# A change to a kernel

A Trainium2 kernel in raw Bass. Each change is traced through the code before it is run; then its result is given, and at the end why.

## The inputs

From the reference program:

~~~python
D_MODEL = 1024
BATCH = 1
SEQ = 2048
DEPTH = 2
DEC_BATCH = 8
DEC_SEQ = 4
PAST_LEN = 2048
PAGE_SIZE = 128
N_AB = (DEPTH + 1) // 2
N_C = DEPTH // 2
EPS = 1e-6
NEG_INF = -1e30
CHUNK = 64
A_HEADS = 8
A_KV_HEADS = 2
A_HEAD_DIM = 64
A_ROPE_DIM = A_HEAD_DIM // 4
ROPE_THETA = 500000.0
IDX_HEADS = 4
IDX_DIM = 64
IDX_ROPE_DIM = IDX_DIM // 4
TOPK_MAX = 256
Q_BLOCK = 128
A_WIDTH = A_HEADS * A_HEAD_DIM
A_KV_WIDTH = A_KV_HEADS * A_HEAD_DIM
IDX_Q_WIDTH = IDX_HEADS * IDX_DIM
B_HEADS = 4
B_QK_DIM = 64
B_V_DIM = 128
B_QK_WIDTH = B_HEADS * B_QK_DIM
B_WIDTH = B_HEADS * B_V_DIM
RET_THETA = 10000.0
C_QK_HEADS = 4
C_V_HEADS = 8
C_QK_DIM = 128
C_V_DIM = 128
C_QK_WIDTH = C_QK_HEADS * C_QK_DIM
C_WIDTH = C_V_HEADS * C_V_DIM
CONV_W = 4
C_CONV_DIM = 2 * C_QK_WIDTH + C_WIDTH
AB_SIZES = (A_WIDTH, A_KV_WIDTH, A_KV_WIDTH, IDX_Q_WIDTH, IDX_DIM, IDX_HEADS, A_WIDTH,
            B_QK_WIDTH, B_QK_WIDTH, B_WIDTH, B_WIDTH)
AB_IN = sum(AB_SIZES)
C_IN = sum(C_SIZES)
def setup_inputs(seed: int = 0) -> dict:
    key = jax.random.key(seed)
    ks = iter(jax.random.split(key, 24))
    def nrm(shape, scale):
        return scale * jax.random.normal(next(ks), shape, F32)
    n_pages = PAST_LEN // PAGE_SIZE
    n_pool = (DEC_BATCH * n_pages * 5) // 4
    page_table = jax.random.permutation(next(ks), n_pool)[:DEC_BATCH * n_pages]
    page_table = page_table.reshape(DEC_BATCH, n_pages).astype(jnp.int32)
    a_log = jnp.log(jax.random.uniform(next(ks), (N_C, C_V_HEADS), F32, 1.0, 16.0))
    dt = jnp.exp(jax.random.uniform(next(ks), (N_C, C_V_HEADS), F32, math.log(1e-3), math.log(1e-1)))
    dt_bias = dt + jnp.log(-jnp.expm1(-dt))
    return {
        'x_prompt': nrm((BATCH, SEQ, D_MODEL), 1.0),
        'x_sample': nrm((DEC_BATCH, DEC_SEQ, D_MODEL), 1.0),
        'cache_k': nrm((N_AB, n_pool, PAGE_SIZE, A_KV_HEADS, A_HEAD_DIM), 1.0),
        'cache_v': nrm((N_AB, n_pool, PAGE_SIZE, A_KV_HEADS, A_HEAD_DIM), 1.0),
        'cache_kidx': nrm((N_AB, n_pool, PAGE_SIZE, IDX_DIM), 1.0),
        'state_ret': nrm((N_AB, DEC_BATCH, B_HEADS, B_QK_DIM, B_V_DIM), 0.3),
        'state_gdn': nrm((N_C, DEC_BATCH, C_V_HEADS, C_QK_DIM, C_V_DIM), 0.1),
        'state_conv': nrm((N_C, DEC_BATCH, CONV_W - 1, C_CONV_DIM), 1.0),
        'page_table': page_table,
        'norm_w': 1.0 + nrm((DEPTH, D_MODEL), 0.02),
        'w_in_ab': nrm((N_AB, D_MODEL, AB_IN), D_MODEL ** -0.5),
        'w_out_ab': nrm((N_AB, AB_OUT, D_MODEL), AB_OUT ** -0.5),
        'gn_ret': 1.0 + nrm((N_AB, B_WIDTH), 0.02),
        'w_in_c': nrm((N_C, D_MODEL, C_IN), D_MODEL ** -0.5),
        'conv_w': nrm((N_C, CONV_W, C_CONV_DIM), CONV_W ** -0.5),
        'a_log': a_log,
        'dt_bias': dt_bias,
        'gdn_norm': 1.0 + nrm((N_C, C_V_DIM), 0.02),
        'w_out_c': nrm((N_C, C_WIDTH, D_MODEL), C_WIDTH ** -0.5),
        'final_norm': 1.0 + nrm((D_MODEL,), 0.02),
    }
def setup_inputs(seed=0):
    import zlib
    import numpy as np
    out = dict(_drawn_inputs(seed))
    spreads = {}
    factors = {'gn_ret': 5.357,
     'gdn_norm': 21.254,
     'final_norm': 8.0,
     'cache_k': 3.282,
     'cache_kidx': 2.733}
    for name, (base, spread) in spreads.items():
        noise = np.random.default_rng([zlib.crc32(name.encode()), seed]).standard_normal(out[name].shape)
        drawn = base * np.exp(spread * noise) if base else spread * noise
        out[name] = __import__('jax').numpy.asarray(drawn.astype(out[name].dtype))
    for name, factor in factors.items():
        out[name] = (out[name] * factor).astype(out[name].dtype)
    return out
~~~

## The kernel

This version passes the check below. Parts that the changes do not touch are left out, as marked.

~~~python
import concourse.bass as bass
from concourse import mybir
from contextlib import ExitStack
import numpy as np
FP = mybir.dt.float32
BF = mybir.dt.bfloat16
I32 = mybir.dt.int32
ALU = mybir.AluOpType
ACT = mybir.ActivationFunctionType
AX = mybir.AxisListType.X
ds = bass.ds
P = 128
D = 1024
KD = D // P
SEQ, DB, DT = 2048, 8, 4
NT = SEQ // P
# ... lines 17 to 21 left out
TOPK = 256
EPS = 1e-6
BIG = 1e30
FAR = 2.0 ** 100
# ... lines 26 to 40 left out
SKEYS = PAST + DT
# ... lines 42 to 45 left out
def constants():
# ... lines 47 to 79 left out
    out["kside"] = np.tile((np.arange(NT) + 1.0) * P - 2 * TOPK + 0.5, (P, 1)).astype(f)
# ... lines 81 to 88 left out
    def link(ins=None):
        n[0] += 1
        if ins is None:
            eng.sem_inc(sem, 1)
        else:
            ins.then_inc(sem, 1)
        eng.wait_ge(sem, n[0])
# ... lines 96 to 318 left out
TWO_H = 6
# ... lines 320 to 322 left out
def mixers_order():
    steps = []
    def add(place, engine, name, *which):
        steps.append((place, engine, name, which))
    for n in range(-4, NT):
# ... lines 328 to 340 left out
            add(b + 13.5, "act", "copy_k", f)
            add(b + 14, "act", "copy_b", f)
            add(b + 14, "act", "tanh", f)
            add(b + 32, "pool", "qdecay", f)
            add(b + 18, "pe", "ret_scores", f)
            add(b + 18.5, "pe", "ret_state", f)
            add(b + 21, "dve", "ret_mask", f)
            add(b + 24, "dve", "gates", f)
            add(b + 23, "pe", "ret_out", f)
            add(b + 25, "dve", "ret_update", f)
            add(b + 23.5, "act", "ret_copy", f)
            add(b + 29, "dve", "gn_mean", f)
            add(b + 33, "pool", "gn_centre", f)
            add(b + 41.5, "dve", "gn_square", f)
            add(b + 39, "pool", "gn_gate", f)
            add(b + (70 if f <= FILL + 1 else 42), "sp", "store_yb", f)
            if f >= 2:
                units = [(c, j) for c in range(len(widths(f))) for j in range(2)]
                for k, (c, j) in enumerate(units):
                    p = b + 30 + 50.0 * k / len(units)
                    add(p - 2, "pe", "index", f, c, j)
                    add(p + 1, "act", "relu", f, c, j)
                    add(p + 4, "dve", "weigh", f, c, j)
                add(b + 89, "dve", "bounds", f)
        g = n + 4
        if g <= NT:
            if g:
                add(b - (60 if g <= TWO_H else 5), "sp", "load_h", g)
            for k in range(16):
                add(b + 8 + 5.5 * k + 1, "pe", "project", g, k // 4, k % 4)
                if g or k >= 4:
                    add(b + 8 + 5.5 * k - 21, "sp", "load_w", g, k // 4, k % 4)
            for k in range(4):
                add(b + 8 + 5.5 * (4 * k + 3) + 4, "act", "keep_b", g, k)
        if g == NT:
            add(b + 100, "sp", "store_b", g)
            add(b + 150, "sp", "store_ret")
        s = n + 2
        if 2 <= s < NT:
            for k in range(STEPS // 2):
                search_step(add, b + 5 + 7.0 * k, s, k)
        s = n + 1
# ... lines 383 to 391 stand in the diff
        if t >= 0:
            k = len(widths(t))
            for r in range(4):
                q = b + 20.0 * r
                for c in range(k):
                    add(q + 20.0 * c / k + 1, "pe", "scores", t, r, c)
                    add(q + 20.0 * (c + 0.7) / k, "dve", "masked", t, r, c)
                add(q + 20, "dve", "maxima", t, r)
                add(q + 21.5, "act", "exp", t, r)
                d = 8.0 / k
                for c in range(k):
                    for a in range(2):
                        p = q + 23 + d * (2 * c + a)
                        add(p, "pe", "turn_p", t, r, a, c)
                        add(p + 3.3, "act", "copy_p", t, r, a, c)
                    add(p + 1.2 * d + 2.4, "pe", "times_v", t, r, c)
            add(b + 86, "dve", "inverse", t)
            add(b + 86, "pool", "gate_a", t)
            add(b + 103.5, "act", "copy_o", t)
            add(b + 107.2, "pe", "turn_o", t)
            add(b + 110, "dve", "out_a", t)
            add(b + 104, "sp", "store_ya", t)
    sample_steps(add)
    out_steps(add)
    steps.sort(key=lambda s: s[0])
    order, nth, count = {}, {}, {}
    for _, engine, name, which in steps:
        order.setdefault(engine, []).append((name, which))
        count[name] = count.get(name, 0) + 1
        nth[(name,) + which] = count[name]
    return order, nth
def sample_steps(add):
    add(-380, "sp", "s_load")
    add(-317, "pool", "s_rope")
    add(-316.5, "pool", "s_select")
    add(-316, "pe", "s_turn")
    add(-315, "dve", "s_spread")
    for c in range(SCH):
        p = -310 + 16.0 * c
        if c < SCH - 1:
            add(p - 9 if c < 2 else p - 12, "sp", "s_stage", c)
            for i in range(HB):
# ... lines 434 to 470 left out
def layer0_mixers(nc, io, S, both):
    ctx = ExitStack()
    with ctx:
# ... lines 474 to 483 left out
        isc = sb("isc", [P, 3, SKEYS])
        sm = sb("sm", [P, 4, SEQ])
        mb = sb("mb", [P, 2, SEQ], BF)
        band, above = sb("band", [P, SKEYS], BF), sb("above", [P, SKEYS], BF)
        overm, signs = sb("overm", [P, SEQ], BF), sb("signs_out", [P, SKEYS], BF)
# ... lines 489 to 501 left out
        ph, hi_c, lo_c, cgt, need, side = [fin[:, i:i + 1] for i in range(6)]
# ... lines 503 to 507 left out
        def o_w(c, n):
            if c < 4:
                return wb[:, c, n, :]
            place = (ikT[:, :], isc[:, 1, :])[c // 2 - 2]
            return place[:, (c % 2) * D + n * CH:(c % 2) * D + (n + 1) * CH]
        s_row = isc[0:SR, 1, :]
# ... lines 514 to 541 left out
        def nth(name, *which):
            return after(NTH[(name,) + which])
# ... lines 544 to 556 left out
        def _(pe):
# ... lines 558 to 656 left out
            def scores(t, r, c):
# ... lines 658 to 663 left out
                bank, last = score_banks(t, u), score_before(t, u)
                if bank is PX and last < unit("scores", NT - 3, 0, 0):
# ... lines 666 to 668 left out
                for a in range(2):
                    half = slice(a * HD, (a + 1) * HD)
                    if u >= 1:
                        pe.wait_ge(S["masked"], after(2 * last + 1 + a))
# ... lines 673 to 779 left out
        def _(act):
# ... lines 781 to 812 left out
            def count_signs(s, k):
                W = (s + 1) * P
# ... lines 815 to 820 left out
                act.activation(signs[:, 0:W], isc[:, s % 3, 0:W], ACT.Sign, bias=mid[:, s % 3:s % 3 + 1], scale=1.0,
# ... lines 822 to 882 left out
                elif name == "copy_k":
                    copy_k(*which)
                elif name == "copy_b":
                    copy_b(*which)
                elif name == "tanh":
                    tanh(*which)
                elif name == "relu":
                    rectify(*which)
                elif name == "signs":
                    count_signs(*which)
                elif name == "side":
                    take_side(*which)
                elif name == "move":
                    move_middle(*which)
                elif name == "ret_copy":
                    ret_copy(*which)
                elif name == "keep_b":
                    keep_b(*which)
                elif name == "exp":
                    exponents(*which)
                elif name == "copy_o":
                    copy_o(*which)
                elif name == "o_copy":
                    o_copy(*which)
                elif name == "s_copy":
                    s_copy(*which)
                elif name == "s_relu":
                    s_rectify(*which)
                else:
                    copy_p(*which)
        @block.vector
        def _(dve):
            link, fresh = link_in(dve, S["dve_link"])
            def weigh(f, c, j):
                u, w = unit("weigh", f, c, j), COLS[f][c]
                dst = isc[:, f % 3, c * CH:c * CH + w]
                wt = [iwc[:, f % 2, 2 * j + a:2 * j + a + 1] for a in range(2)]
                buf = [relu[:, 2 * (u % 2) + a, 0:w] for a in range(2)]
                dve.wait_ge(S["relu_done"], nth("relu", f, c, j))
                if j == 0:
                    if (f, c) == (4, 0):
# ... lines 924 to 930 stand in the diff
                    link(dve.scalar_tensor_tensor(dst, buf[0], wt[0], dst, ALU.mult, ALU.add))
                dve.scalar_tensor_tensor(dst, buf[1], wt[1], dst, ALU.mult, ALU.add).then_inc(S["weighed"], 1)
            def bounds(f):
                k, W = f % 3, (f + 1) * P
                lo, hi, rng = [lohi[:, k, i:i + 1] for i in range(3)]
                m = mid[:, k:k + 1]
                dve.wait_ge(S["weighed"], nth("weigh", f, LAST[f], 1))
                dve.tensor_reduce(lo, isc[:, k, 0:W], AX, ALU.min)
                link(dve.tensor_reduce(hi, isc[:, k, 0:W], AX, ALU.max))
                tail = isc[:, k, f * P:W]
                dve.tensor_tensor(tail, tail, cmask[:, :], ALU.add)
                dve.tensor_scalar(lo, lo, 0.0, None, ALU.min)
                link(dve.tensor_scalar(hi, hi, 0.0, 1e-20, ALU.max, ALU.add))
                if f % 2 == 0:
                    link(dve.tensor_tensor(rng, hi, lo, ALU.subtract))
                    link(dve.tensor_scalar(halves[:, k, :], pow2[:, :], rng, None, ALU.mult))
                    dve.tensor_tensor(m, lo, halves[:, k, 0:1], ALU.add).then_inc(S["bounded"], 1)
                else:
                    link(dve.tensor_tensor(rng, lo, hi, ALU.subtract))
                    link(dve.tensor_scalar(halves[:, k, :], pow2[:, :], rng, None, ALU.mult))
                    dve.tensor_tensor(m, halves[:, k, 0:1], lo, ALU.subtract).then_inc(S["bounded"], 1)
            def count(s, n):
                k, W = s % 3, (s + 1) * P
                m, above_it = mid[:, k:k + 1], cnt[:, k:k + 1]
                if n == 0:
                    dve.wait_ge(S["bounded"], nth("bounds", s))
                else:
# ... lines 958 to 964 stand in the diff
                   .then_inc(S["counted"], 1)
# ... lines 966 to 972 stand in the diff
                    link(dve.tensor_tensor(lo_c, m, w, ALU.subtract))
                else:
                    dve.wait_ge(S["moved"], nth("move", s, STEPS - 1))
                    dve.tensor_scalar(hi_c, m, w, -1.0, ALU.add, ALU.mult)
                    link(dve.tensor_scalar(lo_c, m, w, -1.0, ALU.subtract, ALU.mult))
                if s >= 3:
                    dve.wait_ge(S["over_ready"], nth("over_mask", s - 1))
# ... lines 980 to 995 stand in the diff
                if u == 0:
# ... lines 997 to 1003 stand in the diff
                    dve.wait_ge(S["p_turned"], nth("turn_p", *PAIRS[p], 1, c))
                for a in range(2):
                    dve.wait_ge(S["scores_ps"], after(2 * u + a + 1))
                    dve.tensor_tensor_reduce(sm[:, 2 * (r % 2) + a, c * CH:c * CH + w],
                                             score_banks(t, u)[a][:, 0:w],
                                             mb[:, t % 2, c * CH:c * CH + w], 1.0, -3e38, ALU.add, ALU.max,
                                             mxc[:, r % 2, a, c:c + 1]).then_inc(S["masked"], 1)
            def maxima(t, r):
                out = negm[:, t % 2, 2 * r:2 * r + 2]
                dve.wait_ge(S["masked"], after(2 * unit("masked", t, r, LAST[t]) + 2))
                if LAST[t] == 0:
                    dve.tensor_scalar(out, mxc[:, r % 2, :, 0], -HD ** -0.5, None, ALU.mult).then_inc(S["max_ready"], 1)
                else:
                    link(dve.tensor_reduce(vmax[:, :], mxc[:, r % 2, :, 0:LAST[t] + 1], AX, ALU.max))
                    dve.tensor_scalar(out, vmax[:, :], -HD ** -0.5, None, ALU.mult).then_inc(S["max_ready"], 1)
            def inverse(t):
                dve.wait_ge(S["exp_done"], after(8 * t + 8))
                if t:
                    dve.wait_ge(S["a_gated"], nth("gate_a", t - 1))
                link(dve.tensor_scalar(rinv[:, :], rsum[:, t % 2, :], 2.0, None, ALU.mult))
                dve.reciprocal(rinv[:, :], rinv[:, :]).then_inc(S["inverted"], 1)
            def out_a(t):
                dve.wait_ge(S["o_turned"], nth("turn_o", t))
                dve.wait_ge(S["a_gated"], nth("gate_a", t))
                dve.wait_ge(S["ya_stored"], after(16 * t))
                dve.tensor_tensor(ya[:, :].rearrange("p (a r d) -> p r a d", a=2, d=HD),
                                  PO[:, :].rearrange("p (r a d) -> p r a d", a=2, d=HD),
                                  ga[:, t % 4, :].rearrange("p (a r d) -> p r a d", a=2, d=HD), ALU.mult)\
                   .then_inc(S["a_out"], 1)
            def s_spread():
                dve.wait_ge(S["s_turned"], after(1))
                dve.wait_ge(S["s_c_loaded"], after(16 * 7))
                src = PS[1][:, 0:P].rearrange("p (r t) -> p r t", t=SR).unsqueeze(1).to_broadcast([P, HB, 4, SR])
                dve.tensor_tensor(s_qm.rearrange("p b (r t) -> p b r t", t=SR), src,
                                  s_hm.unsqueeze(2).to_broadcast([P, HB, 4, SR]), ALU.mult)\
                   .then_inc(S["s_spread_done"], 1)
                for a in range(2):
                    lo = a * HD
                    src = PS[1][lo:lo + HD, 4 * SR:5 * SR].rearrange("p (i a t) -> p a i t", i=HB, a=2)[:, a]
                    ins = dve.tensor_copy(s_tail[lo:lo + HD], src)
                ins.then_inc(S["s_spread_done"], 1)
# ... lines 1045 to 1054 left out
            def s_bounds():
# ... lines 1056 to 1062 left out
                link(dve.tensor_tensor(s_rng, s_hi, s_lo, ALU.subtract))
                link(dve.tensor_scalar(s_halves, pow2[0:SR, :], s_rng, None, ALU.mult))
                link(dve.tensor_tensor(s_mid, s_lo, s_halves[:, 0:1], ALU.add))
            def s_count(n):
                link(dve.tensor_scalar(band[0:SR, :], s_row, s_mid, 0.0, ALU.is_gt, ALU.add, accum_out=s_cnt))
                link(dve.tensor_scalar(ph[0:SR], s_cnt, TOPK - 0.5, s_halves[:, n:n + 1], ALU.is_ge, ALU.mult))
                link(dve.scalar_tensor_tensor(s_mid, ph[0:SR], s_halves[:, n + 1:n + 2], s_mid, ALU.subtract, ALU.add))
            def s_rank(k):
                w = s_halves[:, STEPS - 3:STEPS - 2]
                over, tie, more, need_s = above[0:SR, :], signs[0:SR, :], cgt[0:SR], need[0:SR]
                if k == 0:
                    link(dve.tensor_tensor(hi_c[0:SR], s_mid, w, ALU.add))
                    link(dve.tensor_tensor(lo_c[0:SR], s_mid, w, ALU.subtract))
                    link(dve.tensor_scalar(over, s_row, hi_c[0:SR], 0.0, ALU.is_gt, ALU.add, accum_out=more))
                    link(dve.tensor_scalar(need_s, more, -1.0, float(TOPK), ALU.mult, ALU.add))
                elif k == 1:
                    link(dve.scalar_tensor_tensor(tie, s_row, lo_c[0:SR], over, ALU.is_gt, ALU.subtract))
                elif k == 2:
                    link(dve.tensor_tensor_scan(s_row, tie, tie, 0.0, ALU.add, ALU.bypass))
                else:
                    link(dve.scalar_tensor_tensor(tie, s_row, need_s, tie, ALU.is_le, ALU.mult))
                    link(dve.tensor_tensor(tie, tie, over, ALU.add))
                    dve.tensor_scalar(s_row, tie, BIG, -BIG, ALU.mult, ALU.add).then_inc(S["s_mask_ready"], 1)
            def ret_mask(f):
                dve.wait_ge(S["ret_state_ps"], nth("ret_state", f))
                for a in range(2):
                    cols = slice(2 * a * P, 2 * (a + 1) * P)
                    ins = dve.tensor_tensor(attm[:, cols], PX[a][:, 0:2 * P], rmask[:, cols], ALU.mult)
                ins.then_inc(S["ret_masked"], 1)
            def gates(f):
                dve.wait_ge(S["tanh_done"], nth("tanh", f))
                dve.scalar_tensor_tensor(ga[:, f % 4, :], ga[:, f % 4, :], 1.0, prb[:, C_ZA - AW:C_ZA + 512 - AW],
                                         ALU.add, ALU.mult)
                dve.scalar_tensor_tensor(tgb[:, :], tgb[:, :], 1.0, prb[:, C_ZB - AW:C_ZB + 512 - AW],
                                         ALU.add, ALU.mult).then_inc(S["gates_ready"], 1)
            def ret_update(f):
                dve.wait_ge(S["ret_out_ps"], nth("ret_out", f))
                if f:
                    dve.wait_ge(S["ret_updated"], nth("ret_update", f - 1))
                else:
                    dve.wait_ge(S["zeroed"], after(1))
                for j in range(2):
                    ins = dve.scalar_tensor_tensor(rst[:, j, :], rst[:, j, :], cdec2[:, j:j + 1],
                                                   PX[1][:, 2 * P + j * RV:2 * P + (j + 1) * RV],
                                                   ALU.mult, ALU.add)
                ins.then_inc(S["ret_updated"], 1)
            def gn_mean(f):
                dve.wait_ge(S["ret_copied"], nth("ret_copy", f))
                dve.tensor_reduce(gsum[:, :], gx[:, :].rearrange("p (h d) -> p h d", d=RV), AX, ALU.add)\
                   .then_inc(S["gn_summed"], 1)
            def gn_square(f):
                dve.wait_ge(S["gn_centred"], nth("gn_centre", f))
                dve.tensor_reduce(gsq[:, :], gq[:, :].rearrange("p (h d) -> p h d", d=RV), AX, ALU.add)\
                   .then_inc(S["gn_squared"], 1)
            def o_add(T, n):
                dve.wait_ge(S["o_x_loaded"], after(16 * (T + 1)))
                dve.wait_ge(S["o1_stored"], after(16 * T))
                dve.wait_ge(S["o1_ps"], after(2 * T + n + 1))
                dve.tensor_tensor(o_y1[:, n * CH:(n + 1) * CH], o_x[:, n * CH:(n + 1) * CH], PB[:, :], ALU.add)\
                   .then_inc(S["o1_ready"], 1)
            for name, which in ORDER["dve"]:
                if name == "weigh":
                    weigh(*which)
                elif name == "bounds":
                    bounds(*which)
                elif name == "count":
# ... lines 1129 to 1136 stand in the diff
                    maxima(*which)
                elif name == "inverse":
                    inverse(*which)
                elif name == "out_a":
                    out_a(*which)
                elif name == "ret_mask":
                    ret_mask(*which)
                elif name == "gates":
                    gates(*which)
                elif name == "ret_update":
                    ret_update(*which)
                elif name == "gn_mean":
                    gn_mean(*which)
                elif name == "s_spread":
                    s_spread()
                elif name == "s_copy":
                    s_copy(*which)
                elif name == "s_score":
                    s_score(*which)
                elif name == "s_bounds":
                    s_bounds()
                elif name == "s_count":
                    s_count(*which)
                elif name == "s_rank":
                    s_rank(*which)
                elif name == "o_add":
                    o_add(*which)
                else:
                    gn_square(*which)
        @block.gpsimd
        def _(pool):
            link, fresh = link_in(pool, S["pool_link"])
            def rope(f):
                if f:
                    pool.wait_ge(S["a_loaded"], after(48 * f))
                pool.wait_ge(S["b_kept"], nth("keep_b", f, 0))
                if f:
                    pool.wait_ge(S["roped"], nth("rope", f - 1))
                x17 = pra[:, 0:17 * HD].rearrange("p (h d) -> p h d", d=HD)
                ta = rt_a[:, 0:272].rearrange("p (h d) -> p h d", d=16)
                tb = rt_b[:, 0:272].rearrange("p (h d) -> p h d", d=16)
                cos, sin = ropea[:, 0], ropea[:, 1]
# ... lines 1179 to 1189 left out
                link(pool.tensor_tensor(ub[:, :, 32:64], x8[:, :, 0:32], row(1, 32, 64), ALU.mult))
                pool.tensor_tensor(x8, ua, ub, ALU.add).then_inc(S["roped"], 1)
            def values(f):
                if f >= 4:
                    pool.wait_ge(S["weighed"], nth("weigh", f - 2, LAST[f - 2], 1))
                if f == NT // 2:
                    pool.wait_ge(S["projected"], nth("project", TWO_H - 1, 3, 3))
                pool.tensor_copy(iwc[:, f % 2, :], pra[:, C_IW:C_IW + 4]).then_inc(S["iw_kept"], 1)
                pool.tensor_copy(vst[:, f, :], pra[:, C_VA:C_VA + P]).then_inc(S["values_kept"], 1)
            def kdecay(f):
                pool.wait_ge(S["roped"], nth("rope", f))
                if f:
                    pool.wait_ge(S["ret_state_ps"], nth("ret_state", f - 1))
                pool.tensor_tensor(kd[:, :].rearrange("p (h d) -> p h d", d=HD),
                                   prb[:, C_KB - AW:C_KB + 256 - AW].rearrange("p (h d) -> p h d", d=HD),
                                   kdec[:, :].unsqueeze(2).to_broadcast([P, RH, HD]), ALU.mult)\
                    .then_inc(S["kdecayed"], 1)
            def qdecay(f):
                pool.wait_ge(S["b_copied"], nth("copy_b", f))
                if f:
                    pool.wait_ge(S["ret_out_ps"], nth("ret_out", f - 1))
                pool.tensor_tensor(qbd[:, :, :, :].rearrange("p a j t -> p a (j t)"),
                                   qkbT[:, 0:2, :].rearrange("p j t -> p (j t)").unsqueeze(1).to_broadcast([P, 2, 2 * P]),
                                   qdec[:, :].rearrange("p (a c) -> p a c", a=2), ALU.mult).then_inc(S["qdecayed"], 1)
            def gn_centre(f):
                cv = gx[:, :].rearrange("p (h d) -> p h d", d=RV)
                pool.wait_ge(S["gn_summed"], nth("gn_mean", f))
                link(pool.tensor_scalar(gsum[:, :], gsum[:, :], -1.0 / RV, None, ALU.mult))
                link(pool.tensor_tensor(cv, cv, gsum[:, :].unsqueeze(2).to_broadcast([P, RH, RV]), ALU.add))
                pool.tensor_tensor(gq[:, :], gx[:, :], gx[:, :], ALU.mult).then_inc(S["gn_centred"], 1)
            def gn_gate(f):
                cv = gx[:, :].rearrange("p (h d) -> p h d", d=RV)
                pool.wait_ge(S["gn_squared"], nth("gn_square", f))
                link(pool.tensor_scalar(grs[:, :], gsq[:, :], 1.0 / RV, EPS, ALU.mult, ALU.add))
                link(pool.tensor_tensor(grs[:, :], grs[:, :], nhalf[:, :], ALU.pow))
                link(pool.tensor_tensor(cv, cv, grs[:, :].unsqueeze(2).to_broadcast([P, RH, RV]), ALU.mult))
                link(pool.tensor_tensor(gx[:, :], gx[:, :], gng[:, :], ALU.mult))
                pool.wait_ge(S["gates_ready"], nth("gates", f))
                pool.wait_ge(S["yb_stored"], after(16 * f))
                pool.tensor_tensor(yb[:, :], gx[:, :], tgb[:, :], ALU.mult).then_inc(S["gn_gated"], 1)
            def over_mask(s):
# ... lines 1231 to 1237 stand in the diff
                if t:
                    pool.memset(mb[:, t % 2, 0:t * P], 0.0)
                pool.tensor_copy(mb[:, t % 2, t * P:(t + 1) * P], cmask[:, :]).then_inc(S["causal_ready"], 1)
            def gate_a(t):
                g = ga[:, t % 4, :].rearrange("p (a r d) -> p a r d", a=2, d=HD)
                inv = rinv[:, :].rearrange("p (r a) -> p a r", a=2)
                pool.wait_ge(S["inverted"], nth("inverse", t))
                pool.wait_ge(S["gates_ready"], nth("gates", t))
                for a in range(2):
                    ins = pool.tensor_tensor(g[:, a], g[:, a], inv[:, a].unsqueeze(2).to_broadcast([P, 4, HD]), ALU.mult)
                ins.then_inc(S["a_gated"], 1)
            def s_rope():
                pool.wait_ge(S["s_rows_loaded"], after(32))
                x5 = s_pr[:, 0:5 * HD].rearrange("p (h d) -> p h d", d=HD)
                cos, sin = s_tab[:, 0], s_tab[:, 1]
                pool.tensor_tensor(s_ta, x5[:, :, 0:16], cos, ALU.mult)
                pool.tensor_tensor(s_tb[:, :, 0:8], x5[:, :, 8:16], sin[:, :, 0:8], ALU.mult)
                link(pool.tensor_tensor(s_tb[:, :, 8:16], x5[:, :, 0:8], sin[:, :, 8:16], ALU.mult))
                pool.tensor_tensor(x5[:, :, 0:16], s_ta, s_tb, ALU.add).then_inc(S["s_roped"], 1)
            def s_select():
                pool.wait_ge(S["s_c_loaded"], after(16 * 7))
                pool.tensor_scalar(s_wsel, s_rep, s_wcol, None, ALU.mult).then_inc(S["s_selected"], 1)
            pool.memset(rst[:, :, :], 0.0).then_inc(S["zeroed"], 1)
            link(pool.memset(nhalf[:, :], -0.5))
            link(pool.tensor_scalar(gng[:, :], gng[:, :], 0.5, None, ALU.mult))
            for name, which in ORDER["pool"]:
                if name == "rope":
                    rope(*which)
                elif name == "values":
                    values(*which)
                elif name == "kdecay":
                    kdecay(*which)
                elif name == "qdecay":
                    qdecay(*which)
                elif name == "gn_centre":
                    gn_centre(*which)
                elif name == "gn_gate":
                    gn_gate(*which)
                elif name == "over_mask":
                    over_mask(*which)
                elif name == "causal":
# ... lines 1279 to 1286 left out
        def _(sp):
# ... lines 1288 to 1297 left out
            def load_h(g):
                last = g - 1 if g > TWO_H else g - 2
                if last >= 0:
                    sp.wait_ge(S["projected"], nth("project", last, 3, 3))
# ... lines 1302 to 1310 left out
            def s_load():
                rows = slice(SEQ, SEQ + SR)
                sp.wait_ge(S["late_rows"], 16)
                sp.dma_start(s_pr, io["pr_all"][rows, C_IQ:AW]).then_inc(S["s_rows_loaded"], 16)
                sp.dma_start(s_tab, io["ropea"][rows, :].rearrange("p (a h d) -> p a h d", a=2, h=NHEADS17)[:, :, 12:17, :])\
                  .then_inc(S["s_rows_loaded"], 16)
                for dst, src in ((ptT[:, 2, 0:P], io["hm"]), (s_rep, io["rep"]), (s_tmask, io["tmask"])):
                    sp.dma_start(dst, src, allow_slow_non_contiguous=True).then_inc(S["s_c_loaded"], 16)
                for h in range(4):
                    sp.dma_start(s_wcol[h * SR:(h + 1) * SR, :], io["pr_all"][rows, C_IW + h:C_IW + h + 1],
                                 allow_slow_non_contiguous=True).then_inc(S["s_c_loaded"], 16)
            def s_stage(c):
                if c >= 2:
                    sp.wait_ge(S["s_blocks_ps"], after(HB * (c - 1)))
                sp.dma_start(s_staged[:, c % 2, :, :],
                             io["g_idx"][:, :, 4 * c:4 * (c + 1), :, :].rearrange("i p g a d -> p i (g a d)"))\
                  .then_inc(S["s_staged%d" % (c % 2)], 16)
            def s_store():
                sp.wait_ge(S["s_mask_ready"], after(1))
                sp.dma_start(io["mb_s"], s_row).then_inc(S["s_mask_stored"], 16)
            def store_b(g):
                sp.wait_ge(S["b_kept"], nth("keep_b", g, 3))
                sp.dma_start(io["pr_all"][g * P:(g + 1) * P, AW:ABW], prb[:, :]).then_inc(S["sample_stored"], 16)
            def keep(f):
                rows = slice(f * P, (f + 1) * P)
                sp.wait_ge(S["roped"], nth("rope", f))
                for name, a, b in (("k_all", C_KA, C_KA + P), ("v_all", C_VA, C_VA + P), ("ik_all", C_IK, C_IK + HD)):
                    sp.dma_start(io[name][rows, :], pra[:, a:b]).then_inc(S["kv_stored"], 16)
            def store_ret():
                sp.wait_ge(S["ret_updated"], nth("ret_update", NT - 1))
                for h in range(RH):
                    lo = HD * (h % 2)
                    sp.dma_start(io["ret_prompt"][h], rst[lo:lo + HD, h // 2, :]).then_inc(S["ret_stored"], 16)
            def store_yb(f):
                sp.wait_ge(S["gn_gated"], nth("gn_gate", f))
                sp.dma_start(io["yab_all"][f * P:(f + 1) * P, 512:1024], yb[:, :]).then_inc(S["yb_stored"], 16)
            def store_ya(t):
                sp.wait_ge(S["a_out"], nth("out_a", t))
                sp.dma_start(io["yab_all"][t * P:(t + 1) * P, 0:512], ya[:, :]).then_inc(S["ya_stored"], 16)
            def o_weights():
                sp.wait_ge(S["projected"], nth("project", NT, 3, 3))
                for c in range(4):
# ... lines 1353 to 1359 stand in the diff
                      .then_inc(S["wo_loaded"], 16)
            def o_rows(T):
                if T == 0:
                    sp.wait_ge(S["kv_stored"], after(48 * NT))
                    sp.wait_ge(S["ya_stored"], after(16 * NPRE))
                    sp.wait_ge(S["yb_stored"], after(16 * NPRE))
                else:
                    sp.wait_ge(S["oy_turned"], after(2 * T))
                sp.dma_start(o_yab, io["yab_all"][T * P:(T + 1) * P, :]).then_inc(S["o_rows_loaded"], 16)
            def o_x_in(T):
                if T == 0:
                    sp.wait_ge(S["sample_stored"], after(16))
                else:
                    sp.wait_ge(S["o1_ready"], after(2 * T))
                sp.dma_start(o_x, io["x_all"][T * P:(T + 1) * P, :]).then_inc(S["o_x_loaded"], 16)
            def o_store(T):
                sp.wait_ge(S["o1_ready"], after(2 * T + 2))
                sp.dma_start(io["y1_all"][T * P:(T + 1) * P, :], o_y1).then_inc(S["o1_stored"], 16)
            for name, which in ORDER["sp"]:
                if name == "load":
                    load(*which)
                elif name == "load_h":
                    load_h(*which)
                elif name == "load_w":
                    load_w(*which)
                elif name == "store_b":
                    store_b(*which)
                elif name == "store_ret":
                    store_ret()
                elif name == "keep":
                    keep(*which)
                elif name == "store_yb":
                    store_yb(*which)
                elif name == "s_load":
                    s_load()
                elif name == "s_stage":
                    s_stage(*which)
                elif name == "o_weights":
                    o_weights()
                elif name == "o_rows":
                    o_rows(*which)
                elif name == "o_x":
# ... lines 1402 to 1420 left out
LAYER0_SIGNALS = """
    a_gated a_loaded a_out b_copied b_kept b_turned bounded causal_ready counted exp_done
    gates_ready gn_centred gn_gated gn_squared gn_summed h_loaded index_ps inverted iw_kept k_copied k_turned
    kdecayed kv_stored mask_ready masked max_ready moved o_copied o_turned over_counted over_ready p_copied p_turned projected
    q_copied q_turned qdecayed ranked relu_done ret_copied ret_masked ret_out_ps ret_state_ps ret_stored
# ... lines 1426 to 1461 left out
def layer0_samples(nc, io, S):
    ctx = ExitStack()
    with ctx:
# ... lines 1465 to 1476 left out
        mb = sb("mb_s128", [P, SKEYS])
# ... lines 1478 to 1515 left out
        def _(sp):
# ... lines 1517 to 1543 left out
            for i in range(HB):
                sp.dma_start(mb[SR * i:SR * (i + 1), :], io["mb_s"][2 * DT * i:2 * DT * (i + 1), :].partition_broadcast(4))\
# ... lines 1546 to 1732 left out
        def _(dve):
# ... lines 1734 to 1817 left out
            for g in range(2):
                for n, (c0, w) in enumerate(CHUNKS):
                    u = g * NCH + n
                    dve.wait_ge(S["s4_ps"], after(u + 1))
                    dve.tensor_tensor_reduce(sc[g][:, c0:c0 + w], PS[u % 2][:, 0:w], mb[:, c0:c0 + w], 1.0, -3e38, ALU.add,
# ... lines 1823 to 1865 left out
def layer0_out_and_conv(nc, io, S, ab_all, ident, arena):
    ctx = ExitStack()
    with ctx:
# ... lines 1869 to 1941 left out
        def _(sp):
# ... lines 1943 to 2052 left out
            def group(G, last):
                for s in range(GT):
                    T = G * GT + s
                    if s:
                        ahead(T, GT - 1 - s if last else 3)
                    if last and s == GT - 1:
# ... lines 2059 to 2064 left out
                if last:
                    delta_in()
                blocks(G, last)
                if not last:
# ... lines 2069 to 2099 left out
        def _(pe):
# ... lines 2101 to 2127 left out
            def z_proj(T, s, G, last=False):
# ... lines 2129 to 2131 left out
                for n, (a, b) in enumerate(Z_CUTS):
# ... lines 2133 to 2144 left out
                    if last and n == 0:
                        sample_sum()
                    if last and n == 1:
# ... lines 2148 to 2331 left out
            def group(G, last):
                for s in range(GT):
# ... lines 2334 to 2336 left out
                    elif s:
                        ahead(T, s, GT - 1 - s if last else 3)
                    if last and s == GT - 2:
                        sample_turn_y()
                    if last and s == GT - 1:
                        sample_out_proj()
                    z_proj(T, s, G, last and s == GT - 1)
                    if T == 1:
                        turn_state()
                blocks(G, last)
# ... lines 2347 to 2361 left out
        def _(act):
            def z_gate(T, G, last):
                for n in range(2):
# ... lines 2365 to 2373 left out
                    if last and n == 0:
# ... lines 2375 to 2514 left out
            def group(G, last):
                for s in range(GT):
# ... lines 2517 to 2519 left out
                    elif s:
                        ahead(T, s, GT - 1 - s if last else 3)
                    if last and s == GT - 2:
                        sample_turned_y()
                    if last and s == GT - 1:
                        sample_squares()
                    z_gate(T, G, last and s == GT - 1)
                blocks(G, last)
                if not last:
# ... lines 2529 to 2564 left out
        def _(dve):
# ... lines 2566 to 2675 left out
            def exponents(t):
                dve.wait_ge(S["gcb_loaded"], after(16 * (t + 1)))
                dve.wait_ge(S["QKD_ready"], after(t))
                for h in range(GH):
                    ins = dve.scalar_tensor_tensor(dec[:, h, :], gcb[:, h, :], gcl[:, t, h:h + 1], dm[:, M_NEG, :],
                                                   ALU.subtract, ALU.min)
# ... lines 2682 to 2789 left out
            def group(G, last):
                for s in range(GT):
                    T = G * GT + s
                    if s and T + 1 >= NPRE and not (last and s == GT - 1):
                        residual(T + 1)
                    if last and s == GT - 1:
# ... lines 2796 to 2800 left out
                if last:
                    sample_turned_h()
                blocks(G, last)
                if not last and G * GT + GT + 1 >= NPRE:
# ... lines 2805 to 2820 left out
        def _(pool):
# ... lines 2822 to 2837 left out
            def solve(t):
                link(pool.tensor_copy(Xs[:, t], unit))
                pool.wait_ge(S["T_ready"], after(t + 1))
                for j in range(SB - 1):
# ... lines 2842 to 2844 left out
                    ins = pool.tensor_tensor(Xs[:, t, 0:cl, j + 1:SB], Xs[:, t, 0:cl, j + 1:SB], xtmp[:, 0:cl, 0:n],
                                             ALU.subtract)
# ... lines 2847 to 2917 left out
def layer1_delta(nc, io, S, ident, arena):
    ctx = ExitStack()
    with ctx:
# ... lines 2921 to 2968 left out
        def over(m, n):
# ... lines 2970 to 3410 left out
        def _(dve):
# ... lines 3412 to 3427 left out
            def exponents(t):
# ... lines 3429 to 3431 left out
                for h in range(GH):
                    ins = dve.scalar_tensor_tensor(dec[:, h, :], gcb[:, h, :], gcl[:, rows(t), h:h + 1], dm[:, m, :],
                                                   ALU.subtract, ALU.min)
# ... lines 3435 to 3499 left out
            def solve_end(t):
                dve.wait_ge(S["xs_ready"], after(t + 1))
                for j in range(SB - 1 - TAIL, SB - 1):
# ... lines 3503 to 3506 left out
                    link(dve.tensor_tensor(Xs[:, t % 2, 0:cl, j + 1:SB], Xs[:, t % 2, 0:cl, j + 1:SB], xend[:, 0:cl, 0:n],
                                           ALU.subtract))
# ... lines 3509 to 3602 left out
        def _(pool):
# ... lines 3604 to 3620 left out
            def solve(t, first, end):
# ... lines 3622 to 3625 left out
                for j in range(first, end):
# ... lines 3627 to 3630 left out
                    ins = pool.tensor_tensor(Xs[:, t % 2, 0:cl, j + 1:SB], Xs[:, t % 2, 0:cl, j + 1:SB], xtmp[:, 0:cl, 0:n],
                                             ALU.subtract)
# ... lines 3633 to 3749 left out
~~~

## The check

Each version is built for the chip and then run in the instruction-level simulator with its race detector on. The run must end, and the outputs must be finite and agree with the reference within bounds. A version can fail by a data race, a semaphore race, a deadlock, NaN or inf, wrong values, a read of memory that it has not written, or a refusal by the build. The simulator fills memory that was never written with NaN and refuses most reads of bytes that still belong to an earlier tile. The race detector takes semaphore waits and drains, with what follows from them, as order. Queue order serves between TensorE's matmuls and transposes, except in the row-tile case below; on another engine it does not order a compute instruction's write after an earlier compute instruction's read, whatever the distance. It also counts as data races, when nothing orders them, two engines on one PSUM bank and 32-partition quadrant, reads included; two matmuls from different row tiles of one tiling mode into one bank and quadrant; and two Pool instructions in which different Q7 cores both read or both write the same 16 partitions, the cores being counted from each operand's start partition. A wait on an engine's compute instruction covers its earlier compute instructions. Most reads of SBUF or PSUM bytes last written under another tensor's name are refused, padding included.

## Change 1, to the kernel above

~~~diff
--- before.py
+++ after.py
@@ -383,9 +383,9 @@
         if 2 <= s < NT:
             for k in range(STEPS // 2, STEPS):
                 search_step(add, b + 3 + 6.0 * (k - STEPS // 2), s, k)
-            add(b + 80.5, "dve", "rank", s)
-            add(b + 81.5, "pool", "over_mask", s)
-            add(b + 81.8, "dve", "mask", s)
+            add(b + 78.6, "dve", "rank", s)
+            add(b + 79, "pool", "over_mask", s)
+            add(b + 81.8, "dve", "ties", s)
         elif 0 <= s < 2:
             add(b + 68, "pool", "causal", s)
         t = n
@@ -924,7 +924,7 @@
                         dve.wait_ge(S["s_mask_stored"], after(16))
                     dve.wait_ge(S["iw_kept"], nth("values", f))
                     if f >= 5:
-                        dve.wait_ge(S["mask_ready"], nth("mask", f - 3))
+                        dve.wait_ge(S["mask_ready"], nth("ties", f - 3))
                     link(dve.tensor_scalar(dst, buf[0], wt[0], None, ALU.mult))
                 else:
                     dve.wait_ge(S["weighed"], nth("weigh", f, c, 0))
@@ -958,7 +958,7 @@
                     dve.wait_ge(S["counted"], nth("count", s, n - 1))
                 last = s - 1 if n >= 11 else s - 2
                 if last >= 2:
-                    dve.wait_ge(S["mask_ready"], nth("mask", last))
+                    dve.wait_ge(S["mask_ready"], nth("ties", last))
                 link(dve.tensor_scalar(band[:, 0:W], isc[:, k, 0:W], m, 0.0, ALU.is_gt, ALU.add, accum_out=above_it))
                 link(dve.tensor_scalar(ph, above_it, TOPK - 0.5, halves[:, k, n:n + 1], ALU.is_ge, ALU.mult))
                 dve.scalar_tensor_tensor(m, ph, halves[:, k, n + 1:n + 2], m, ALU.subtract, ALU.add)\
@@ -966,7 +966,7 @@
             def rank(s):
                 k, W = s % 3, (s + 1) * P
                 m, w = mid[:, k:k + 1], halves[:, k, STEPS - 3:STEPS - 2]
-                over, tie, order = above[:, 0:W], band[:, 0:W], isc[:, k, 0:W]
+                over = above[:, 0:W]
                 if s % 2 == 0:
                     dve.wait_ge(S["counted"], nth("count", s, STEPS - 1))
                     dve.tensor_tensor(hi_c, m, w, ALU.add)
@@ -980,16 +980,16 @@
                 dve.tensor_scalar(over, isc[:, k, 0:W], hi_c, 0.0, ALU.is_gt, ALU.add, accum_out=cgt)\
                    .then_inc(S["over_counted"], 1)
                 dve.wait_ge(S["over_counted"], nth("rank", s))
-                dve.tensor_scalar(need, cgt, -1.0, float(TOPK), ALU.mult, ALU.add)
-                link(dve.scalar_tensor_tensor(tie, isc[:, k, 0:W], lo_c, over, ALU.is_gt, ALU.subtract))
-                link(dve.tensor_tensor_scan(order, tie, tie, 0.0, ALU.add, ALU.bypass))
-                dve.scalar_tensor_tensor(tie, order, need, tie, ALU.is_le, ALU.mult).then_inc(S["ranked"], 1)
-            def mask(s):
-                W = (s + 1) * P
+                dve.tensor_scalar(need, cgt, FAR, -FAR * TOPK, ALU.mult, ALU.add).then_inc(S["ranked"], 1)
+            def ties(s):
+                k, W = s % 3, (s + 1) * P
+                hidden, tie, order = overm[:, 0:W], band[:, 0:W], isc[:, k, 0:W]
                 dve.wait_ge(S["ranked"], nth("rank", s))
                 dve.wait_ge(S["over_ready"], nth("over_mask", s))
-                dve.scalar_tensor_tensor(mb[:, s % 2, 0:W], band[:, 0:W], FAR, overm[:, 0:W], ALU.mult, ALU.add)\
-                   .then_inc(S["mask_ready"], 1)
+                link(dve.scalar_tensor_tensor(tie, order, lo_c, hidden, ALU.is_gt, ALU.mult))
+                link(dve.tensor_tensor_scan(order, tie, tie, 0.0, ALU.add, ALU.bypass))
+                link(dve.scalar_tensor_tensor(tie, order, need, tie, ALU.is_ge, ALU.mult))
+                dve.tensor_tensor(mb[:, s % 2, 0:W], hidden, tie, ALU.subtract).then_inc(S["mask_ready"], 1)
             def masked(t, r, c):
                 u, w = unit("masked", t, r, c), COLS[t][c]
                 p = 4 * t + r - 2
@@ -997,7 +997,7 @@
                     dve.wait_ge(S["s_index_ps"], after(SCH))
                 if c == 0 and r == 0:
                     if t >= 2:
-                        dve.wait_ge(S["mask_ready"], nth("mask", t))
+                        dve.wait_ge(S["mask_ready"], nth("ties", t))
                     else:
                         dve.wait_ge(S["causal_ready"], nth("causal", t))
                 if p >= 0 and c <= LAST[PAIRS[p][0]]:
@@ -1129,8 +1129,8 @@
                     count(*which)
                 elif name == "rank":
                     rank(*which)
-                elif name == "mask":
-                    mask(*which)
+                elif name == "ties":
+                    ties(*which)
                 elif name == "masked":
                     masked(*which)
                 elif name == "maxima":
@@ -1231,7 +1231,7 @@
                 W = (s + 1) * P
                 pool.wait_ge(S["over_counted"], nth("rank", s))
                 if s >= 3:
-                    pool.wait_ge(S["mask_ready"], nth("mask", s - 1))
+                    pool.wait_ge(S["mask_ready"], nth("ties", s - 1))
                 pool.tensor_scalar(overm[:, 0:W], above[:, 0:W], FAR, -FAR, ALU.mult, ALU.add)\
                     .then_inc(S["over_ready"], 1)
             def causal(t):
@@ -1353,7 +1353,7 @@
                     sp.dma_start(wb[:, c, :, :].rearrange("p a w -> p (a w)"), io["w_out_ab"][c * P:(c + 1) * P, :])\
                       .then_inc(S["wo_loaded"], 16)
                 sp.wait_ge(S["index_ps"], nth("index", NT - 1, LAST[NT - 1], 1))
-                sp.wait_ge(S["ranked"], nth("rank", NT - 3))
+                sp.wait_ge(S["mask_ready"], nth("ties", NT - 3))
                 for c in range(4, KD):
                     place = (ikT[:, :], isc[:, 1, :])[c // 2 - 2]
                     sp.dma_start(place[:, (c % 2) * D:(c % 2 + 1) * D], io["w_out_ab"][c * P:(c + 1) * P, :])\
~~~

### Trace

1. Hunks in order.
   - Schedule: `rank` goes from b+80.5 to b+78.6, `over_mask` from 81.5 to 79, and `mask` at 81.8 becomes `ties`.
   - `weigh`, `count`, `masked` and `over_mask`: their `mask_ready` waits are renamed to `ties`.
   - `rank`: loses the tie, scan and select instructions. `need` changes scale and now carries the `ranked` increment.
   - `ties`: reads `isc[s%3]`, `lo_c`, `overm` and `need`; writes `band`, `isc[s%3]` and `mb[s%2]`; increments `mask_ready`.
   - Dispatch: renamed.
   - `o_weights`: waits on `mask_ready` for `ties(13)` in place of `ranked` for `rank(13)`.

2. Arithmetic. Does the new form give the old mask?
   - Pool gives `overm = above*FAR - FAR`: 0 for a key over `hi_c`, -2^100 otherwise. Both are exact in bfloat16.
   - `tie = (isc > lo_c) * hidden` is -2^100 for a key in the tie zone and ±0 elsewhere. An over key multiplies by 0, so no subtraction of `over` is needed.
   - The scan gives -n·2^100. With n at most 2048 this is exact in float32 and far from overflow.
   - `need = cgt*FAR - FAR*TOPK` is -(256-cgt)·2^100. With cgt = 250 it is -6·2^100.
   - `order >= need` is then n <= 6, the old `order <= need` with the sign turned.
   - The last line, `hidden - tie`, gives 0 for an over key, 0 for an accepted tie, and -2^100 for a rejected tie or a low key. The old `tie*FAR + overm` gave the same three cases.
   - A causally hidden score lies below `lo_c`, so it gets -2^100 - (∓0) = -2^100. Values agree.

3. Operand legality. `lo_c` and `need` are [P,1] columns of `fin`, used as pointer scalars as before. All tensors are in SBUF, start at partition 0 and have width W. The select uses its tensors in place element for element. The scan reads `band` and writes `isc`, the same operand types as before. The immediates are 2^100 and -2^108, within float32. No new buffer is added.

4. Read-after-write within `ties(s)`. The Trainium skill says on the VectorE page that a DVE drain does not make a same-engine read-after-write safe.
   - `need`: its write increments `ranked`, and `ties` opens with `dve.wait_ge(S["ranked"], nth("rank", s))`.
   - `lo_c`: its write is under `link` in both parity branches of `rank`.
   - `overm`: `over_ready` for `over_mask(s)`.
   - Each of the first three `ties` instructions is under `link`, so `tie`, `order` and the new `tie` are complete before their readers. Closed.

5. In `rank(s)`, `need` reads `cgt` after `dve.wait_ge(S["over_counted"], nth("rank", s))`. Closed by that line.

6. Lifetimes now run past `rank`. Can `rank(s+1)` overwrite `lo_c` or `need` before `ties(s)` has read them? `ties(s)` precedes it on the queue at 81.8 of its period, about a period earlier. Queue order alone does not order a write after a read on this engine, but the readers of `lo_c` (first instruction) and of `need` (third) are both linked, so the DVE has waited for them. `hi_c` and `cgt` are read only in `rank`, whose reads are covered by `over_counted` and `ranked`.

7. `isc[s%3]` is now overwritten by the scan in `ties`, not in `rank`.
   - Earlier readers: for even s, the counts' `isc` reads are linked. For odd s, the ACT `signs` reads precede `move(s, STEPS-1)`, which `rank` awaits through `S["moved"]`. The over count in `rank` is awaited through `over_counted`.
   - Next writer: `weigh(s+3)`. For f=5 it waits on `ties(2)`, for f=15 on `ties(12)`: `nth("ties", f - 3)`. Slots match, 5%3 = 2.
   - The output weights overwrite `isc[:, 1, :]`. Its last user is s=13 (13%3 = 1), and f=16 does not exist. `ranked` would no longer cover the scan, but the moved wait `S["mask_ready"], nth("ties", NT - 3)` does: it is for the twelfth `ties` from s=2.

8. `band`. Could a count of the next search write it during `ties(s)`?
   - In period n, s=n+1 is finished while s'=n+2 runs its first half at b+5+7k. `count(s', n<11)` waits only on `ties(s'-2)`, the previous period's.
   - k=10 has base place b+75, before 81.8. From 11 on, the count waits on `ties(s'-1)`, so it must follow 81.8; a k=11 in the first half would have base 82. `search_step` and `STEPS` are left out.
   - A count before `ties` has its `band` write linked, so the overwrite by `ties` is ordered. `rank` no longer touches `band`, which shortens its use from 80.5 to 81.8.

9. `overm` and `above`. `over_mask(s+1)` waits on `ties(s)` before rewriting `overm`; the last `ties` instruction, which reads `hidden`, is the one that increments `mask_ready`. `rank(s+1)` waits on `over_ready` for `over_mask(s)` before rewriting `above`. Both closed.

10. `mb[s%2]`. Its previous readers are `masked(s-2, ...)`. `maxima(s-2, 3)` waits on `S["masked"]` to the last chunk, one period before. For s=2, `masked(0)` also awaited the Pool's `causal(0)`. `masked(s)` waits on `ties(s)`. Closed.

11. Does the new order form a cycle?
   - Last `masked` of r=3 with four chunks: 60 + 20·3.7/4 = 78.5; with three, 78.0; with one, 74. So `rank` at 78.6 follows them, then `maxima` 80, then `ties` 81.8.
   - `rank(s)` needs the last search step of s, base b+3+6·(STEPS/2-1): 63 for 22 steps, 69 for 24. The offsets inside `search_step` are unseen, but steps 6 apart leave room below 78.6.
   - Pool at 79 waits on `rank` at 78.6 and on `ties(s-1)` a period back. DVE at 81.8 waits on Pool at 79. No printed Pool step lies between 79 and 81.5 except `over_mask`.
   - ACT `exp` at 81.5 waits on `maxima` at 80, before `ties`.
   - `o_weights`: `ties(13)` is at 81.8 of period 12, and `project(16,3,3)`, already awaited, is at 91.5 of that period. No new cycle.

12. First and last trips. s=2: `over_mask` has no `ties` wait (s >= 3 only), `rank` likewise. The sample rank, which shares `hi_c`, `lo_c`, `cgt`, `need` and `above`, ends before `weigh(4,0)`, which waits on `s_mask_stored` around b+30 of period 1, before `rank(2)` at b+78.6. s=15: n=14, `masked(15)` follows in period 15. Every printed `nth("mask", ...)` is replaced; a use in left-out lines cannot be checked.

13. Weighing. No fault was found. The riskiest new access is the late read of `lo_c` and `need` in `ties`, closed by its linked instructions. Next is the scan's later overwrite of `isc[:, 1, :]` against the weight load, closed by the moved `mask_ready` wait. What remains is the unseen offsets and lines. The forecast is a pass.

Verdict before the run: it passes the check (chance of passing: 88 in 100).

### Result

The version passed the check. It also gave the right result on a Trainium2 chip.

## Why change 1 passed

A near version failed with a data race:

~~~text
RaceCondition: Single-core race (core 0)
WRITE(isc) without proper synchronization with prior op READ(isc) which is DVE instruction #1655, but this WRITE is only synchronized with DVE instructions through #1652. The current op is SDMA packets on HWDGE queue of SP (qSPDynamicHW) engines 0,1,2,3,4,5,6,7,8,9,10,11,12,13,14,15 (#648 on engine 0).
[cut]
~~~

From that version to this one:

~~~diff
--- before.py
+++ after.py
@@ -1354,5 +1354,5 @@
                       .then_inc(S["wo_loaded"], 16)
                 sp.wait_ge(S["index_ps"], nth("index", NT - 1, LAST[NT - 1], 1))
-                sp.wait_ge(S["ranked"], nth("rank", NT - 3))
+                sp.wait_ge(S["mask_ready"], nth("ties", NT - 3))
                 for c in range(4, KD):
                     place = (ikT[:, :], isc[:, 1, :])[c // 2 - 2]
~~~

The change could most easily have broken at the reuse of `isc[:, 1, :]` for output weights. The scan for s = 13 reads `band` and writes over `isc` slot 13 % 3 = 1. Before the change `rank(13)` did this, and `ranked` sat on its last instruction, so waiting for `ranked` covered every `isc` access. Now `ranked` sits on `need`, while `ties(13)` later reads `isc`, scans into it and reads it again over W = 14·128 = 1792 columns. The weight load for c = 6 and 7 writes columns 0 to 2047 of that slot. `sp.wait_ge(S["mask_ready"], nth("ties", NT - 3))` closes this because `mask_ready` is incremented by the last instruction of `ties`, after the linked scan and select.

The near version differs only in waiting on `ranked` there. Its message reports an SP DMA write of `isc` ordered only through DVE instruction #1652, with a read at #1655 left open. Likely #1655 is one of the `isc` reads in `ties(13)`; the message does not name it. The rule, from the check's text, is that a wait on an engine's compute instruction covers its earlier compute instructions; it does not cover later ones.

The values hold exactly: powers of two times small integers, with the comparison turned. The version also gave the right result on a chip; the near version's chip behaviour is not run.

The trace in hindsight. Step 7 decided it: it saw that `ranked` "would no longer cover the scan" and named the moved wait, for the twelfth `ties` (s = 2 to 13).

Step 6 is false in "`hi_c` and `cgt` are read only in `rank`": `s_rank` also reads `hi_c[0:SR]` and, as `more`, `cgt[0:SR]`. Step 12 itself says the columns are shared, and `s_mask_stored` orders the sample rank first, so nothing follows from it.

Steps 7 (`move`), 8 and 11 (`search_step`, `STEPS`, Pool places) and 12 (the period of f = 4) rest partly on left-out lines. The pass settles, for the simulator, the doubts about a cycle, about `band`, and about a leftover `nth("mask", ...)`.

To carry over. When work on a buffer moves behind an instruction that carries a semaphore, find every wait on that semaphore that guarded the buffer's reuse, on DMA queues too, and check that it now names the increment after the last access.
